# A change to a kernel

A Trainium2 kernel in raw Bass. Each change is traced through the code before it is run; then its result is given, and at the end why.

## The inputs

From the reference program:

~~~python
D_MODEL = 1024
BATCH = 1
SEQ = 4096
DEPTH = 1
DEC_BATCH = 1
DEC_SEQ = 32
PAST_LEN = 4096
CHUNK = 64
D_MIX = D_MODEL
D_A = D_MIX // 2
D_B = D_MIX - D_A
CONV_A = 3
CONV_B = 31
RMS_EPS = 1e-6
LN_EPS = 1e-5
D_IN = 4 * D_A + 3 * D_B
SPLITS = [D_A, 2 * D_A, 3 * D_A, 4 * D_A, 4 * D_A + D_B, 4 * D_A + 2 * D_B]
kernel_name = "hybrid_shortconv_conformerconv_stream_step"
_drawn_inputs = setup_inputs
def setup_inputs(seed: int = 0) -> dict:
    key = jax.random.key(seed)
    ks = jax.random.split(key, 14)
    f32 = jnp.float32
    return {
        "x_prompt": jax.random.normal(ks[0], (BATCH, SEQ, D_MODEL), f32),
        "x_sample": jax.random.normal(ks[1], (DEC_BATCH, DEC_SEQ, D_MODEL), f32),
        "state_conv_a": jax.random.normal(ks[2], (DEPTH, DEC_BATCH, CONV_A - 1, D_A), f32),
        "state_conv_b": 0.5 * jax.random.normal(ks[3], (DEPTH, DEC_BATCH, CONV_B - 1, D_B), f32),
        "norm_g": 1.0 + 0.02 * jax.random.normal(ks[4], (DEPTH, D_MODEL), f32),
        "w_in": jax.random.normal(ks[5], (DEPTH, D_MODEL, D_IN), f32) * D_MODEL ** -0.5,
        "conv_a_w": jax.random.normal(ks[6], (DEPTH, CONV_A, D_A), f32) * CONV_A ** -0.5,
        "conv_b_w": jax.random.normal(ks[7], (DEPTH, CONV_B, D_B), f32) * CONV_B ** -0.5,
        "conv_b_bias": 0.02 * jax.random.normal(ks[8], (DEPTH, D_B), f32),
        "ln_b_g": 1.0 + 0.02 * jax.random.normal(ks[9], (DEPTH, D_B), f32),
        "ln_b_b": 0.02 * jax.random.normal(ks[10], (DEPTH, D_B), f32),
        "w_out": jax.random.normal(ks[11], (DEPTH, D_MIX, D_MODEL), f32) * D_MIX ** -0.5,
        "final_norm_g": 1.0 + 0.02 * jax.random.normal(ks[12], (D_MODEL,), f32),
    }
def setup_inputs(seed=0):
    import zlib
    import numpy as np
    out = dict(_drawn_inputs(seed))
    spreads = {}
    factors = {'conv_b_bias': 6.37, 'ln_b_g': 8.0, 'ln_b_b': 8.0, 'final_norm_g': 2.888}
    for name, (base, spread) in spreads.items():
        noise = np.random.default_rng([zlib.crc32(name.encode()), seed]).standard_normal(out[name].shape)
        drawn = base * np.exp(spread * noise) if base else spread * noise
        out[name] = __import__('jax').numpy.asarray(drawn.astype(out[name].dtype))
    for name, factor in factors.items():
        out[name] = (out[name] * factor).astype(out[name].dtype)
    return out
~~~

## The kernel

This version passes the check below. Parts that the changes do not touch are left out, as marked.

~~~python
import concourse.bass as bass
from concourse import mybir
from contextlib import ExitStack
F32 = mybir.dt.float32
F32R = mybir.dt.float32r
I32 = mybir.dt.int32
ALU = mybir.AluOpType
ACT = mybir.ActivationFunctionType
P = 128
D = 1024
KC = D // P
DA = 512
JT = DA // P
SEQ, SAMPLE = 4096, 32
KA, KB = 3, 31
HA, HB = KA - 1, KB - 1
RMS_EPS, LN_EPS = 1e-6, 1e-5
RMS_SCALE = D ** -0.5
PASSES = 2
BLOCKS = 9
TB = 460
PAD = BLOCKS * TB - SEQ - SAMPLE
S0, P0 = PAD, PAD + SAMPLE
TOK = BLOCKS * TB
STAT_COLS = 4
STAT_ROWS = TB // STAT_COLS
VW = HB + SAMPLE + HB + (TB - P0)
VH = VW - TB - HB
UW = HA + TB
UH0 = UW - (HA + SAMPLE + HA + TB - P0)
ACCW = VW - HB
AC0 = ACCW - TB
TILES = [("g", 0), ("a", 0), ("g", 1), ("a", 1), ("zb", 0), ("zb", 1), ("h", 0), ("c", 0),
         ("b", 0), ("z", 0), ("h", 1), ("c", 1), ("b", 1), ("z", 1)]
SECTION = {"h": 0, "b": 1, "c": 2, "z": 3, "a": 4, "g": 5, "zb": 6}
M = len(TILES)
AT = {t: m for m, t in enumerate(TILES)}
ACT_TILES = [m for m, (k, _) in enumerate(TILES) if k in ("g", "zb", "h", "z")]
PROJ_BANKS = 7
STAT_BANK = 7
SLOT = 2 * D
LEAD = 3
EARLY = 8
def splits_at(p, i, m):
    if not isinstance(i, int):
        return None
    if p == 0 and i == 0:
        return (0, m + LEAD) if 0 <= m and m + LEAD < M else None
    if i == 0:
        return (p, EARLY + m) if 0 <= m and EARLY + m < M else None
    if i == BLOCKS - 1:
        return (p + 1, m - 2) if 2 <= m < 2 + EARLY else None
    return None
LN_AT = {"centre": 3, "square_sums": 5, "var_low": 6, "normalise": 7, "gate": 11, "b_low": 13}
TAPS = [(0, k) for k in range(13)]
_a, _b = [(1, k) for k in range(KB)], [(0, k) for k in range(13, KB)]
for _k in range(KB):
    TAPS.append(_a[_k])
    if _k < len(_b):
        TAPS.append(_b[_k])
NT = len(TAPS)
TAP_AT = {t: x for x, t in enumerate(TAPS)}
TAP_STOPS = {1: 13, 3: 22, 4: 29, 5: 36, 6: 43, 7: 45, 8: 48, 9: 50, 10: 54, 11: 57, 12: NT}
SQUARE_AT = {0: 0, 1: 1}
RSTD_AT = 7
SCALE_AT = [{8: 0, 9: 1}, {2: 0, 3: 1}]
HIGH_AT = [{10: 0, 11: 1}, {4: 0, 5: 1}]
LOW_AT = [{11: 0, 12: 1}, {5: 0, 6: 1}]
HALF = KC // 2
OB = 512
RT = OB // P
OBLOCKS = SEQ // OB
LN_OPS = 18
SAMPLE_ROWS = SEQ // P
RSQRT_SEED = 1597463007.0
def build_program(nc, A):
    ctx = ExitStack()
    with ctx:
        def sb(name, shape, dt=F32, scope=ctx):
            return scope.enter_context(nc.sbuf_tensor(name, shape, dt))
        def sb_two(name, shape, scope=ctx):
            with ExitStack() as short:
                split = sb(name, shape, F32R, short)
            return split, sb(f"{name}_f32", shape, F32, scope)
        def sem(name):
            return ctx.enter_context(nc.semaphore(name))
        conv_d = nc.dram_tensor("conv_spill", [DA, TOK], F32).ap()
        zb_d = nc.dram_tensor("zb_spill", [DA, TOK], F32).ap()
        outa_d = nc.dram_tensor("outa_spill", [DA, TOK], F32).ap()
        rstd_d = nc.dram_tensor("rstd_spill", [1, BLOCKS * P * STAT_COLS], F32).ap()
        W, W_f32 = sb_two("w_split", [P, 12 * SLOT])
        raw = sb("w_raw", [P, 2, D])
        ident = sb("ident", [P, P])
        mean_w, mean_w_f32 = sb_two("mean_w", [P, P])
        gain = sb("gain", [P, KC])
        wb = sb("conv_b_taps", [P, JT, KB])
        bias_b = sb("conv_b_bias_sb", [P, JT])
        wa = sb("conv_a_taps", [P, JT, KA])
        hist_b = sb("hist_b", [P, JT, HB])
        hist_a = sb("hist_a", [P, JT, HA])
        ln_g = sb("ln_g", [P, JT])
        ln_b = sb("ln_b", [P, JT])
        minus_half = sb("minus_half", [P, 1])
        eps = sb("rms_eps", [P, 1])
        ones = sb("ones", [P, 1])
        x_var = sb("x_mean_square_eps", [P, STAT_COLS])
        x_rs = sb("x_rstd_columns", [P, STAT_COLS])
        ssq = sb("row_mean_sq", [P, 2])
        mean_sq = sb("row_mean_sq_eps", [P, 2])
        rstd = sb("rstd", [P, 2])
        early = ExitStack()
        xT0, xT0_f32 = sb_two("xT0", [P, 2, KC, TB], early)
        spread = sb("rstd_spread", [P, TB], F32, early)
        sb("early_gap", [P, 4 * OB - TB], F32, early)
        W2 = sb("w_split_2", [P, 2 * SLOT], F32R, early)
        xT1, xT1_f32 = sb_two("xT1", [P, 2, KC, TB], early)
        xT, xT_f32 = [xT0, xT1], [xT0_f32, xT1_f32]
        v = sb("v", [P, 2, VW], F32, early)
        u = sb("u", [P, 2, UW], F32, early)
        tmp = sb("gates", [P, 2, TB], F32, early)
        acc = sb("conv_b_acc", [P, 2, ACCW], F32, early)
        szb = sb("szb", [P, TB], F32, early)
        ca = sb("conv_a_acc", [P, TB], F32, early)
        early.close()
# ... lines 125 to 131 left out
        def slot(m):
            t, n = (W, m) if m < 12 else (W2, m - 12)
            return t[:, n * SLOT:n * SLOT + D], t[:, n * SLOT + D:(n + 1) * SLOT]
        mix1, mix1_f32 = (t[:, 8 * SLOT:12 * SLOT].rearrange("p (l e t) -> p l e t", l=2, t=OB)
                          for t in (W, W_f32))
        MIX = [mix1, mix2[:, :, :, :]]
        MIX_F32 = [mix1_f32, mix2_f32[:, :, :, :]]
        ps = ctx.enter_context(nc.psum_tensor("ps", [P, 8, 512], F32))
        def x_stats(N):
            if isinstance(N, int) and N == 0:
                return ps[0:STAT_ROWS, 0:STAT_COLS, 0]
            return ps[0:STAT_ROWS, STAT_BANK, 0:STAT_COLS]
        def chunks_of(q, part, a, b):
            return xT_f32[q][:, part, a:b, :]
        def half_of(q, h, part):
            return chunks_of(q, part, HALF * h, HALF * (h + 1))
        QUARTERS = [(2 * r, 2 * r + 2) for r in range(4)]
        def out_pair(s):
            return ps[:, 2 * s:2 * s + 2, :].rearrange("p b t -> p (b t)")
        const_in = sem("const_in")
        ready0 = sem("pool_consts_ready")
# ... lines 153 to 179 left out
        gated = sem("gated_steps")
        conv_out = sem("conv_out")
        conv_out0 = sem("conv_out_sample")
        zb_out = sem("zb_out")
        outa_out = sem("outa_out")
# ... lines 185 to 209 left out
        def by_vector(c):
            return c < M * PASSES and c % 2 == 0
        def by_scalar(c):
            return LEAD <= c < M * PASSES and c % 2 == 0
        SCALED_BY_SCALAR = [c for c in range(M * PASSES) if by_scalar(c)]
        def weight_split(c):
            if by_vector(c):
                return w_lo_v, c // 2 + 1
            in_passes = M * PASSES
            return w_lo_p, c // 2 + 1 if c < in_passes else in_passes // 2 + c - in_passes + 1
        def need(eng, s, value):
            if not (isinstance(value, int) and value <= 0):
                eng.wait_ge(s, value)
        def v_count(p, i, j):
            return 20 * p + 2 * (j + 1) if first(i) else 20 * p + 3 + 2 * i + j
        STEP = {"u": (2, 1), "taps": (5, 4), "b": (7, 5), "out": (9, 6)}
        def gated_count(p, i, j, what, back=0):
            if first(i):
                return 114 * p + 9 * j + STEP[what][0] - back
            return 114 * p + 6 + 12 * i + 6 * j + STEP[what][1] - back
        def gated_count_before(p, i, j, what):
            if first(i):
                return gated_count(p - 1, BLOCKS - 1, j, what) if p else 0
            return 114 * p + 12 * i - 6 + 6 * j + STEP[what][1]
        def edge_count(p, i):
            return 21 * p + 5 if first(i) else 21 * p + 5 + 2 * i
        def first(i):
            return isinstance(i, int) and i == 0
        def run_blocks(eng, block, peeled=1):
            for p in range(PASSES):
                pairs = (BLOCKS - peeled) // 2 - 1
                for i in range(peeled):
                    block(p, i, i + BLOCKS * p, (BLOCKS * p + i) % 2)
                with eng.Fori(0, pairs) as it:
                    for o in range(2):
                        i = 2 * it + (peeled + o)
                        block(p, i, i + BLOCKS * p, (BLOCKS * p + peeled + o) % 2)
                for i in range(peeled + 2 * pairs, BLOCKS):
                    block(p, i, i + BLOCKS * p, (BLOCKS * p + i) % 2)
        def following(p, i):
            return (p + 1, 0) if isinstance(i, int) and i == BLOCKS - 1 else (p, i + 1)
        LAST = PASSES * BLOCKS - 1
        def last(n):
            return isinstance(n, int) and n == LAST
        def ln_cols(L):
            return S0 if is_last(L) else P0 + L * OB
        def ln_width(L):
            return P if is_last(L) else OB
        def run_steps(eng, step):
            for L in (0, 1):
                step(L, L % 2)
            with eng.Fori(0, (OBLOCKS - 4) // 2) as it:
                for o in range(2):
                    step(2 * it + (2 + o), o)
            for L in range(OBLOCKS - 2, OBLOCKS + 1):
                step(L, L % 2)
        def row_tiles(L):
            if is_last(L):
                return [(SAMPLE_ROWS, 0, SAMPLE)]
            return [(RT * L + r, r % 2, P) for r in range(RT)]
        def more(L, ahead):
            return not (isinstance(L, int) and L + ahead > OBLOCKS)
        def is_last(L):
            return isinstance(L, int) and L == OBLOCKS
        def ln_event(L, k):
            return LN_OPS * L + k
        block = ctx.enter_context(nc.Block())
        @block.sync
        def _(sp):
            chan = lambda t: t.rearrange("(j p) k -> p j k", p=P)
            consts = [(wb[:, :, :], chan(A["conv_b_w"])), (wa[:, :, :], chan(A["conv_a_w"])),
                      (hist_b[:, :, :], chan(A["state_conv_b"])), (hist_a[:, :, :], chan(A["state_conv_a"])),
                      (bias_b[:, :], A["conv_b_bias"]),
                      (ln_g[:, :], A["ln_b_g"]), (ln_b[:, :], A["ln_b_b"])]
            def load_x(i, q, h):
                src = A["xT"][i, :, h]
                sp.dma_start(half_of(q, h, 1), src.rearrange("p (k t) -> p k t", t=TB)).then_inc(x_in[h], 16)
            def send_rstd(i, N):
                sp.wait_ge(x_rstd, N + 1)
                dst = rstd_d[0, bass.ds(P * STAT_COLS * i, TB)].rearrange("(r c) -> r c", c=STAT_COLS)
                sp.dma_start(dst, x_rs[0:STAT_ROWS, :]).then_inc(x_rstd_out, 16)
            def spread_rstd(p, i, N):
                columns = bass.ds(P * STAT_COLS * i, TB)
                if p == 0:
                    sp.wait_ge(x_rstd_out, 16 * (N + 1))
                else:
                    sp.wait_ge(x_scaled, 2 * N)
                sp.dma_start(spread[:, :], rstd_d[:, columns].to_broadcast([P, TB])
                             ).then_inc(x_spread, 16)
            def load_w(p, m):
                c = M * p + m
                if c >= 2:
                    sp.wait_ge(*weight_split(c - 2))
                if p < PASSES:
                    k, j = TILES[m]
                    src = A["w_in"][SECTION[k] * JT + 2 * p + j]
                else:
                    src = A["w_out"][P * m:P * (m + 1), :]
                sp.dma_start(raw[:, c % 2, :], src).then_inc(w_in_s[c % 2], 16)
            def spill(dram, p, j, nj=1):
                return dram[P * (2 * p + j):P * (2 * p + j + nj), :].rearrange("(j p) t -> p j t", p=P)
            def store_conv(p, i, n):
                sp.wait_ge(taps_done, NT * n + NT)
                dst = spill(conv_d, p, 0, 2)
                if first(i):
                    sp.dma_start(dst[:, :, S0:P0], acc[:, :, 0:SAMPLE]).then_inc(conv_out0, 16)
                    sp.dma_start(dst[:, :, P0:TB], acc[:, :, AC0 + P0:]).then_inc(conv_out, 16)
                else:
                    sp.dma_start(dst[:, :, bass.ds(TB * i, TB)], acc[:, :, AC0:]).then_inc(conv_out, 16)
            def store_zb(p, i, n, j):
                sp.wait_ge(act_evac, 8 * n + 3 + j)
                sp.dma_start(spill(zb_d, p, j)[:, 0, bass.ds(TB * i, TB)], szb[:, :]).then_inc(zb_out, 16)
            def store_outa(p, i, n, j):
                sp.wait_ge(gated, gated_count(p, i, j, "out"))
                sp.dma_start(spill(outa_d, p, j)[:, 0, bass.ds(TB * i, TB)], tmp[:, 1, :]).then_inc(outa_out, 16)
            def store_states(p, i, kind):
                vs, us = (HB + SAMPLE - HB, UH0 + SAMPLE) if kind == "sample" else (VW - HB, UW - HA)
                sp.wait_ge(v_ready, v_count(p, i, 1))
                sp.dma_start(spill(A[f"new_b_{kind}"], p, 0, 2), v[:, :, vs:vs + HB]).then_inc(state_out, 16)
                sp.wait_ge(gated, gated_count(p, i, 1, "u"))
                sp.dma_start(spill(A[f"new_a_{kind}"], p, 0, 2), u[:, :, us:us + HA]).then_inc(state_out, 16)
            def load_cb(L, s):
                if not isinstance(L, int) or L >= 2:
                    sp.wait_ge(ln, ln_event(L - 2, LN_OPS))
                w = ln_width(L)
                src = conv_d.rearrange("(j p) t -> p j t", p=P)[:, :, bass.ds(ln_cols(L), w)]
                sp.dma_start(cb[s][:, :, 0:w], src).then_inc(cb_in[s], 16)
            def load_mix(L, s):
                if not isinstance(L, int) or L >= 2:
                    sp.wait_ge(out_done, RT * (L - 1))
                w = ln_width(L)
                for at, dram, arrived in ((0, outa_d, oa_in), (JT, zb_d, zt_in)):
                    if isinstance(L, int) and L == 0:
                        sp.wait_ge(projected, M * LAST + (9 if at == 0 else 10))
                    src = dram.rearrange("(j p) t -> p j t", p=P)[:, :, bass.ds(ln_cols(L), w)]
                    sp.dma_start(MIX_F32[s][:, 0, at:at + JT, 0:w], src).then_inc(arrived[s], 16)
            def proj_block(p, i, n, q):
                nxt = following(p, i)
                for m in range(-1, M):
                    w = splits_at(p, i, m + 1)
                    if w:
                        load_w(*w)
                    if m == -1 and not last(n):
                        need(sp, projected, M * n)
                        for h in range(2):
                            load_x(nxt[1], 1 - q, h)
                    if m == RSTD_AT and nxt[0] == 0:
                        send_rstd(nxt[1], n + 1)
                    if m == (-1 if nxt[0] else RSTD_AT + 1) and not last(n):
                        spread_rstd(*nxt, n + 1)
                    if m == 1 and not first(i):
                        store_conv(p, i - 1, n - 1)
                    if m == -1 and last(n):
                        sp.wait_ge(projected, M * LAST)
                        sp.wait_ge(conv_out, 16 * (LAST - 1))
                        sp.wait_ge(conv_out0, 16 * PASSES)
                        load_cb(0, 0)
                    if m == 3 and last(n):
                        load_cb(1, 1)
                        sp.dma_start(fgain[:, :], A["final_norm_g"].to_broadcast([P, D])).then_inc(fg_in, 16)
                    if m == AT["z", 0] and last(n):
                        sp.wait_ge(zb_out, 32 * (LAST + 1))
                        sp.wait_ge(outa_out, 32 * LAST)
# ... lines 373 to 375 left out
                    if m in (AT["z", 0], AT["z", 1]):
                        store_outa(p, i, n, int(m == AT["z", 1]))
                if first(i):
                    store_states(p, i, "sample")
                if isinstance(i, int) and i == BLOCKS - 1:
                    store_states(p, i, "prompt")
                    if not last(n):
                        store_conv(p, i, n)
            load_x(0, 0, 0)
# ... lines 385 to 387 left out
            load_w(0, 1)
            for dst, src in consts:
                sp.dma_start(dst, src).then_inc(const_in, 16)
            send_rstd(0, 0)
            load_w(0, 2)
            run_blocks(sp, proj_block, peeled=3)
            def rows_of(R, name):
                if isinstance(R, int) and R == SAMPLE_ROWS:
                    return A[f"{name}_sample"]
                return A[f"{name}_prompt"][bass.ds(P * R, P), :]
            def load_residual(R, s, rows):
                need(sp, h_done, R - 1)
                src = rows_of(R, "x")
                sp.dma_start(raw[0:rows, s, :], src).then_inc(res_in[s], 16)
            def store_y(R, s, rows):
                sp.wait_ge(y_done, R + 1)
                sp.dma_start(rows_of(R, "y"), hrow[0:rows, s, :]).then_inc(y_out[s], 16)
            def step(L, s):
                if isinstance(L, int) and L == 1:
                    store_conv(PASSES - 1, BLOCKS - 1, LAST)
                    sp.wait_ge(conv_out, 16 * (LAST + 1))
                if more(L, 2):
                    load_cb(L + 2, s)
                for r, (R, rs, rows) in enumerate(row_tiles(L)):
                    if not is_last(L):
                        sample = isinstance(R, int) and R + 1 == SAMPLE_ROWS
                        load_residual(R + 1, (rs + 1) % 2, SAMPLE if sample else P)
# ... lines 415 to 421 left out
            load_mix(1, 1)
            sp.wait_ge(conv_out, 16 * LAST)
            sp.wait_ge(state_out, 64 * PASSES)
            run_steps(sp, step)
# ... lines 426 to 428 left out
        def _(pool):
# ... lines 430 to 437 left out
            def row_rstd(r, rows, count):
                pool.wait_ge(h_sumsq, count)
                pool.tensor_tensor(mean_sq[0:rows, r:r + 1], ssq[0:rows, r:r + 1], eps[0:rows, :],
                                   ALU.add).then_inc(h_ms, 1)
                pool.wait_ge(h_ms, count)
                pool.tensor_tensor(rstd[0:rows, r:r + 1], mean_sq[0:rows, r:r + 1],
                                   minus_half[0:rows, :], ALU.pow).then_inc(h_rstd, 1)
            def x_sum_step(N, q, step):
                if step:
                    pool.wait_ge(x_sum, 4 * (N - 1) + step)
                else:
                    pool.wait_ge(x_sq, 2 * N + 2)
                to, of, k = [(0, 4, 2), (2, 6, 2), (0, 2, 2), (0, 1, 1)][step]
                sq = xT_f32[q][:, 0]
                pool.tensor_tensor(sq[:, to:to + k], sq[:, to:to + k], sq[:, of:of + k], ALU.add).then_inc(x_sum, 1)
            def x_row_rstd(N):
                pool.wait_ge(x_ms, N + 1)
                need(pool, x_rstd_out, 16 * N)
                pool.tensor_tensor(x_rs[0:STAT_ROWS, :], x_var[0:STAT_ROWS, :],
                                   minus_half[0:STAT_ROWS, :].to_broadcast([STAT_ROWS, STAT_COLS]),
                                   ALU.pow).then_inc(x_rstd, 1)
            def x_scale(N, q, a, b):
                pool.wait_ge(x_in[a // HALF], 16 * (N + 1))
                if isinstance(N, int) and N == 0:
                    pool.wait_ge(x_spread0, 2)
                else:
                    pool.wait_ge(x_spread, 16 * N)
                raw_x = chunks_of(q, 1, a, b)
                pool.tensor_tensor(raw_x, raw_x, spread[:, :].unsqueeze(1).to_broadcast([P, b - a, TB]),
                                   ALU.mult).then_inc(x_scaled, 1)
            def scale_w(p, m):
                c = M * p + m
                pool.wait_ge(w_in_s[c % 2], 16 * (c // 2 + 1))
                w = raw[:, c % 2, :].rearrange("p (k c) -> p k c", k=KC)
                pool.tensor_tensor(w, w, gain[:, :].unsqueeze(2).to_broadcast([P, KC, P]),
                                   ALU.mult).then_inc(w_scaled, 1)
            def weight_low(p, m):
                c = M * p + m
                pool.wait_ge(w_hi, c + 1)
                hi, lo = slot(m)
                pool.tensor_tensor(lo, raw[:, c % 2, :], hi.bitcast(F32), ALU.subtract).then_inc(w_lo_p, 1)
            def sums(L, s):
                w = ln_width(L)
                pool.wait_ge(cb_in[s], 8 * (L - s) + 16)
                if not isinstance(L, int) or L >= 1:
                    pool.wait_ge(ln, ln_event(L - 1, 16))
                pool.tensor_tensor(ta[:, :, 0:w], cb[s][:, 0:2, 0:w], cb[s][:, 2:4, 0:w],
                                   ALU.add).then_inc(ln_sum, 1)
                pool.wait_ge(ln_sum, 2 * L + 1)
                pool.tensor_tensor(ta[:, 0, 0:w], ta[:, 0, 0:w], ta[:, 1, 0:w], ALU.add).then_inc(ln_sum, 1)
            def sum_low(L):
                w = ln_width(L)
                pool.wait_ge(ln_sum_hi, L + 1)
                pool.tensor_tensor(ta_split[:, 0, 0:w], ta[:, 0, 0:w], ta_split[:, 1, 0:w].bitcast(F32),
                                   ALU.subtract).then_inc(ln_sum_lo, 1)
            def a_low(L, s):
                w = ln_width(L)
                pool.wait_ge(a_hi, L + 1)
                pool.tensor_tensor(MIX[s][:, 0, 0:JT, 0:w], MIX_F32[s][:, 0, 0:JT, 0:w],
                                   MIX[s][:, 1, 0:JT, 0:w].bitcast(F32), ALU.subtract).then_inc(a_lo, 1)
            def proj_block(p, i, n, q):
                for m in range(-1, M):
                    w = splits_at(p, i, m)
                    if w and not by_vector(M * w[0] + w[1]):
                        weight_low(*w)
                    w = splits_at(p, i, m + 1)
                    if w and w[0] < PASSES and not by_scalar(M * w[0] + w[1]):
                        scale_w(*w)
                    if not last(n):
                        if 1 <= m <= 4 and following(p, i)[0] == 0:
                            x_sum_step(n + 1, 1 - q, m - 1)
# ... lines 509 to 511 left out
                        if m in scale_at:
                            h = scale_at[m]
                            x_scale(n + 1, 1 - q, HALF * h, HALF * (h + 1))
                    if last(n) and m == 1:
                        sums(0, 0)
                        sum_low(0)
                    if last(n) and m == M - 4:
                        sums(1, 1)
                        sum_low(1)
                    if last(n) and m == M - 2:
                        a_low(0, 0)
            pool.wait_ge(gain_in, 16)
# ... lines 524 to 531 left out
            def step(L, s):
                for r, (R, rs, rows) in enumerate(row_tiles(L)):
                    row_rstd(rs, rows, R + 1)
                    if r == 0 and more(L, 1):
                        a_low(L + 1, 1 - s)
                    if r == 1 and more(L, 2):
                        sums(L + 2, s)
                        sum_low(L + 2)
            run_steps(pool, step)
        @block.scalar
        def _(act):
            def square(N, q, h):
                act.wait_ge(x_in[h], 16 * (N + 1))
                act.activation(half_of(q, h, 0), half_of(q, h, 1), ACT.Square,
                               scale=RMS_SCALE).then_inc(x_sq, 1)
            def x_mean_square(N):
                act.wait_ge(x_stat, N + 1)
                act.activation(x_var[0:STAT_ROWS, :], x_stats(N), ACT.Identity,
                               bias=eps[0:STAT_ROWS, :]).then_inc(x_ms, 1)
            def high(N, q, h):
                act.wait_ge(x_scaled, 2 * N + h + 1)
                act.activation(xT[q][:, 0, HALF * h:HALF * (h + 1), :], half_of(q, h, 1), ACT.Copy).then_inc(x_hi, 1)
            def high_first(r):
                act.wait_ge(*[(x_scaled0, 1), (x_scaled0, 2), (x_scaled, 1), (x_scaled, 2)][r])
                a, b = QUARTERS[r]
                act.activation(xT[0][:, 0, a:b, :], chunks_of(0, 1, a, b), ACT.Copy).then_inc(x_hi, 1)
# ... lines 558 to 572 left out
            def evacuate(p, i, n, q, m):
                kind, j = TILES[m]
                e = ACT_TILES.index(m)
                act.wait_ge(projected, M * n + m + 1)
                bank = ps[:, m % PROJ_BANKS, 0:TB]
                if kind == "g":
                    if j == 0:
                        need(act, gated, gated_count_before(p, i, 1, "u"))
                    else:
                        need(act, outa_out, 32 * n)
                    act.activation(tmp[:, j, :], bank, ACT.Sigmoid).then_inc(act_evac, 1)
                elif kind == "zb":
                    need(act, zb_out, 32 * n + 16 * j)
                    act.activation(szb[:, :], bank, ACT.Silu).then_inc(act_evac, 1)
                elif kind == "h":
# ... lines 588 to 598 left out
            def mixed_a_high(L, s):
                w = ln_width(L)
                act.wait_ge(oa_in[s], 8 * (L - s) + 16)
                if isinstance(L, int) and L == 0:
                    act.wait_ge(projected, M * LAST + 11)
                act.activation(MIX[s][:, 1, 0:JT, 0:w], MIX_F32[s][:, 0, 0:JT, 0:w],
                               ACT.Copy).then_inc(a_hi, 1)
            def squares(L, s):
                w = ln_width(L)
                act.wait_ge(ln, ln_event(L, 1))
                act.activation(tb[:, :, 0:w], cb[s][:, 0:2, 0:w], ACT.Square).then_inc(ln_sq, 1)
                act.wait_ge(ln_mean, L + 1)
                act.activation(ta[:, :, 0:w], cb[s][:, 2:4, 0:w], ACT.Square).then_inc(ln_sq, 1)
            def sum_high(L):
                w = ln_width(L)
                act.wait_ge(ln_sum, 2 * L + 2)
                act.activation(ta_split[:, 1, 0:w], ta[:, 0, 0:w], ACT.Copy).then_inc(ln_sum_hi, 1)
            def var_high(L):
                w = ln_width(L)
                act.wait_ge(ln, ln_event(L, 3))
                act.activation(tb_split[:, 1, 0:w], tb[:, 0, 0:w], ACT.Copy).then_inc(ln_var_hi, 1)
            def silus(L, s):
                w = ln_width(L)
                act.wait_ge(ln, ln_event(L, 16))
                for j in range(JT):
                    act.activation(cb[s][:, j, 0:w], cb[s][:, j, 0:w], ACT.Silu, scale=ln_g[:, j:j + 1],
                                   bias=ln_b[:, j:j + 1]).then_inc(ln_silu, 1)
            def mixed_b_high(L, s):
                w = ln_width(L)
                act.wait_ge(ln, ln_event(L, 17))
                if isinstance(L, int) and L == 0:
                    act.wait_ge(projected, M * LAST + 12)
                act.activation(MIX[s][:, 1, JT:, 0:w], cb[s][:, :, 0:w], ACT.Copy).then_inc(b_hi, 1)
            first_ln = {LN_AT["centre"]: [squares], LN_AT["normalise"] + 2: [silus],
                        M - 3: [mixed_a_high], M - 2: [mixed_b_high]}
            def proj_block(p, i, n, q):
                for m in range(-1, M):
                    w = splits_at(p, i, m)
                    if w:
                        weight_high(*w)
                    if m in ACT_TILES:
                        evacuate(p, i, n, q, m)
                    if last(n):
                        for what in first_ln.get(m, []):
                            what(0, 0)
                        if m in (1, M - 4):
                            sum_high(int(m > 1))
                        if m == LN_AT["square_sums"]:
                            var_high(0)
                        continue
                    nxt = following(p, i)
                    if m in SQUARE_AT and nxt[0] == 0:
                        square(n + 1, 1 - q, SQUARE_AT[m])
                    if m == RSTD_AT and nxt[0] == 0:
                        x_mean_square(n + 1)
                    if m in HIGH_AT[nxt[0]]:
                        high(n + 1, 1 - q, HIGH_AT[nxt[0]][m])
            square(0, 0, 0)
            square(0, 0, 1)
            act.wait_ge(ready0, 5)
            x_mean_square(0)
            weight_high(0, 0)
            act.wait_ge(x_spread0, 1)
            act.activation(spread[:, :], ps[:, STAT_BANK, 0:TB], ACT.Copy).then_inc(x_spread0, 1)
            weight_high(0, 1)
            for r in range(4):
                high_first(r)
            weight_high(0, 2)
            run_blocks(act, proj_block)
            def row_square(R, s, rows):
                act.wait_ge(h_done, R + 1)
                act.activation(out_pair(2)[0:rows, :], hrow[0:rows, s, :], ACT.Square, scale=RMS_SCALE,
                               accum_out=ssq[0:rows, s:s + 1]).then_inc(h_sumsq, 1)
            def step(L, s):
                for r, tile in enumerate(row_tiles(L)):
                    if r == 0 and more(L, 1):
                        squares(L + 1, 1 - s)
                        var_high(L + 1)
                    row_square(*tile)
                    if more(L, 1) and r < 3:
                        (mixed_a_high, silus, mixed_b_high)[r](L + 1, 1 - s)
                    if more(L, 2) and r == 1:
                        sum_high(L + 2)
            run_steps(act, step)
        @block.vector
        def _(dve):
            def low(N, q, h):
                dve.wait_ge(x_hi, 2 * N + h + 3)
                take_low(q, HALF * h, HALF * (h + 1))
            def take_low(q, a, b):
                dve.tensor_tensor(xT[q][:, 1, a:b, :], chunks_of(q, 1, a, b),
                                  xT[q][:, 0, a:b, :].bitcast(F32), ALU.subtract).then_inc(x_lo, 1)
            def weight_low(p, m):
                c = M * p + m
                dve.wait_ge(w_hi, c + 1)
                hi, lo = slot(m)
                dve.tensor_tensor(lo, raw[:, c % 2, :], hi.bitcast(F32), ALU.subtract).then_inc(w_lo_v, 1)
            def window_edges(p, i, n):
                need(dve, taps_done, NT * n)
                if first(i):
                    js = slice(2 * p, 2 * p + 2)
                    need(dve, state_out, 64 * p)
                    dve.tensor_copy(v[:, :, 0:HB], hist_b[:, js, :]).then_inc(edges, 1)
                    dve.memset(v[:, :, HB + SAMPLE:2 * HB + SAMPLE], 0.0).then_inc(edges, 1)
                    dve.tensor_copy(u[:, :, UH0:UH0 + HA], hist_a[:, js, :]).then_inc(edges, 1)
                    dve.memset(u[:, :, UH0 + HA + SAMPLE:P0 + HA], 0.0).then_inc(edges, 1)
                    dve.memset(u[:, :, 0:UH0], 0.0).then_inc(edges, 1)
                else:
                    dve.wait_ge(state_out, 64 * p + 32)
                    dve.tensor_copy(v[:, :, VH:VH + HB], v[:, :, VW - HB:VW]).then_inc(edges, 1)
                    dve.tensor_copy(u[:, :, 0:HA], u[:, :, UW - HA:UW]).then_inc(edges, 1)
            def make_v(p, i, n, q, j):
                if j == 0:
                    dve.wait_ge(edges, edge_count(p, i))
                dve.wait_ge(act_evac, 8 * n + 1 + j)
                dve.wait_ge(projected, M * n + AT["a", j] + 1)
                bank = AT["a", j] % PROJ_BANKS
                parts = [(HB, S0, SAMPLE), (VH + HB + P0, P0, TB - P0)] if first(i) else [(VH + HB, 0, TB)]
                for at, c, w in parts:
                    dve.tensor_tensor(v[:, j, at:at + w], ps[:, bank, c:c + w], tmp[:, j, c:c + w],
                                      ALU.mult).then_inc(v_ready, 1)
            def tap(p, i, n, x):
                j, k = TAPS[x]
                a, w = (0, ACCW) if first(i) else (AC0, TB)
                window, dst = v[:, j, a + k:a + k + w], acc[:, j, a:a + w]
                jj = 2 * p + j
                if k == 0:
                    if j == 0:
                        need(dve, conv_out, 16 * n)
                        if not first(i) or p:
                            dve.wait_ge(conv_out0, 16 * (p + (not first(i))))
                    dve.wait_ge(v_ready, v_count(p, i, j))
                    dve.tensor_scalar(dst, window, wb[:, jj, 0:1], bias_b[:, jj:jj + 1], ALU.mult,
                                      ALU.add).then_inc(taps_done, 1)
                else:
                    dve.wait_ge(taps_done, NT * n + TAP_AT[j, k - 1] + 1)
                    dve.scalar_tensor_tensor(dst, window, wb[:, jj, k:k + 1], dst, ALU.mult,
                                             ALU.add).then_inc(taps_done, 1)
            def conv_a(p, i, n, q, j):
                dve.wait_ge(act_evac, 8 * n + (5 if j == 0 else 7))
                dve.wait_ge(projected, M * n + AT["c", j] + 1)
                bank = AT["c", j] % PROJ_BANKS
                parts = [(UH0 + HA, S0, SAMPLE), (HA + P0, P0, TB - P0)] if first(i) else [(HA, 0, TB)]
                need(dve, gated, gated_count(p, i, j, "u", back=len(parts)))
                for at, c, w in parts:
                    dve.tensor_tensor(u[:, j, at:at + w], ps[:, bank, c:c + w], tmp[:, 0, c:c + w],
                                      ALU.mult).then_inc(gated, 1)
                jj = 2 * p + j
                for k in range(KA):
                    dve.wait_ge(gated, gated_count(p, i, j, "taps", back=KA - k))
                    if k == 0:
                        dve.tensor_scalar(ca[:, :], u[:, j, 0:TB], wa[:, jj, 0:1], None,
                                          ALU.mult).then_inc(gated, 1)
                    else:
                        dve.scalar_tensor_tensor(ca[:, :], u[:, j, k:k + TB], wa[:, jj, k:k + 1],
                                                 ca[:, :], ALU.mult, ALU.add).then_inc(gated, 1)
            def halves(i):
                return [(UH0, S0, SAMPLE), (P0, P0, TB - P0)] if first(i) else [(0, 0, TB)]
            def gate_b(p, i, n, q, j):
                dve.wait_ge(projected, M * n + AT["b", j] + 1)
                dve.wait_ge(gated, gated_count(p, i, j, "taps"))
                bank = AT["b", j] % PROJ_BANKS
                for a, c, w in halves(i):
                    dve.tensor_tensor(ca[:, a:a + w], ps[:, bank, c:c + w], ca[:, a:a + w],
                                      ALU.mult).then_inc(gated, 1)
            def gate_z(p, i, n, q, j):
                dve.wait_ge(act_evac, 8 * n + (6 if j == 0 else 8))
                dve.wait_ge(gated, gated_count(p, i, j, "b"))
                for a, c, w in halves(i):
                    dve.tensor_tensor(tmp[:, 1, c:c + w], ca[:, a:a + w], tmp[:, 1, c:c + w],
                                      ALU.mult).then_inc(gated, 1)
            serve = {AT["a", 0]: (make_v, 0), AT["a", 1]: (make_v, 1), AT["c", 0]: (conv_a, 0),
                     AT["b", 0]: (gate_b, 0), AT["z", 0]: (gate_z, 0), AT["c", 1]: (conv_a, 1),
                     AT["b", 1]: (gate_b, 1), AT["z", 1]: (gate_z, 1)}
            tap_stops_last = {1: 8, 3: 13, 4: 19, 5: 25, 6: 31, 7: 35, 8: 40, 9: 42, 10: 46}
            def chained(L, k, instruction):
                need(dve, ln, ln_event(L, k - 1))
                instruction().then_inc(ln, 1)
            def centre(L, s):
                w = ln_width(L)
                dve.wait_ge(ln_mean, L + 1)
                mean = ps[:, STAT_BANK, 0:w].unsqueeze(1).to_broadcast([P, JT, w])
                chained(L, 1, lambda: dve.tensor_tensor(cb[s][:, :, 0:w], cb[s][:, :, 0:w], mean, ALU.subtract))
            def square_sums(L, s):
                w = ln_width(L)
                dve.wait_ge(ln_sq, 2 * L + 2)
                chained(L, 2, lambda: dve.tensor_tensor(tb[:, :, 0:w], tb[:, :, 0:w], ta[:, :, 0:w], ALU.add))
                chained(L, 3, lambda: dve.tensor_tensor(tb[:, 0, 0:w], tb[:, 0, 0:w], tb[:, 1, 0:w], ALU.add))
            def var_low(L, s):
                w = ln_width(L)
                dve.wait_ge(ln_var_hi, L + 1)
                chained(L, 4, lambda: dve.tensor_tensor(tb_split[:, 0, 0:w], tb[:, 0, 0:w],
                                                        tb_split[:, 1, 0:w].bitcast(F32), ALU.subtract))
            def normalise(L, s):
                w = ln_width(L)
                var, y, t = ps[:, STAT_BANK, 0:w], ta[:, 0, 0:w], ta[:, 1, 0:w]
                dve.wait_ge(ln_var, L + 1)
                chained(L, 5, lambda: dve.tensor_scalar(y, var, LN_EPS, None, ALU.add))
                chained(L, 6, lambda: dve.tensor_scalar(y.bitcast(I32), y.bitcast(I32), -0.5, RSQRT_SEED,
                                                        ALU.mult, ALU.add))
                for k in range(3):
                    chained(L, 7 + 3 * k, lambda: dve.scalar_tensor_tensor(t, y, -0.5, y, ALU.mult, ALU.mult))
                    chained(L, 8 + 3 * k, lambda: dve.scalar_tensor_tensor(t, var, LN_EPS, t, ALU.add, ALU.mult))
                    chained(L, 9 + 3 * k, lambda: dve.scalar_tensor_tensor(y, t, 1.5, y, ALU.add, ALU.mult))
                yb = y.unsqueeze(1).to_broadcast([P, JT, w])
                chained(L, 16, lambda: dve.tensor_tensor(cb[s][:, :, 0:w], cb[s][:, :, 0:w], yb, ALU.mult))
            def gate(L, s):
                w = ln_width(L)
                dve.wait_ge(zt_in[s], 8 * (L - s) + 16)
                dve.wait_ge(ln_silu, 4 * L + 4)
                chained(L, 17, lambda: dve.tensor_tensor(cb[s][:, :, 0:w], cb[s][:, :, 0:w],
                                                         MIX_F32[s][:, 0, JT:, 0:w], ALU.mult))
            def b_low(L, s):
                w = ln_width(L)
                dve.wait_ge(b_hi, L + 1)
                chained(L, 18, lambda: dve.tensor_tensor(MIX[s][:, 0, JT:, 0:w], cb[s][:, :, 0:w],
                                                         MIX[s][:, 1, JT:, 0:w].bitcast(F32), ALU.subtract))
            first_ln = {LN_AT["centre"]: [centre], LN_AT["square_sums"]: [square_sums],
                        LN_AT["var_low"]: [var_low], LN_AT["normalise"]: [normalise], LN_AT["gate"]: [gate],
                        LN_AT["b_low"]: [b_low]}
            taps_left = []
            def take_taps(L, count):
                if isinstance(L, int) and L == 0:
                    for x in taps_left[:count]:
                        tap(PASSES - 1, BLOCKS - 1, LAST, x)
                    del taps_left[:count]
            def proj_block(p, i, n, q):
                done = 0
                stops = tap_stops_last if last(n) else TAP_STOPS
                window_edges(p, i, n)
                for m in range(M):
                    w = splits_at(p, i, m)
                    if w and by_vector(M * w[0] + w[1]):
                        weight_low(*w)
                    if not last(n) and m in LOW_AT[following(p, i)[0]]:
                        low(n + 1, 1 - q, LOW_AT[following(p, i)[0]][m])
                    if last(n):
                        for what in first_ln.get(m, []):
                            what(0, 0)
# ... lines 838 to 841 left out
                    done = max(done, stops.get(m, done))
                if not last(n):
                    for x in range(done, NT):
                        tap(p, i, n, x)
# ... lines 846 to 854 left out
            dve.wait_ge(x_spread0, 2)
            for a, b in QUARTERS[0:2]:
                part = chunks_of(0, 1, a, b)
                dve.tensor_tensor(part, part, spread[:, :].unsqueeze(1).to_broadcast([P, 2, TB]),
                                  ALU.mult).then_inc(x_scaled0, 1)
            for r, (a, b) in enumerate(QUARTERS):
                dve.wait_ge(x_hi, r + 1)
                take_low(0, a, b)
            weight_low(0, 2)
            dve.wait_ge(ready0, 6)
            dve.tensor_copy(mean_w[:, :], mean_w_f32[:, :]).then_inc(mean_w_ready, 1)
            dve.wait_ge(const_in, 112)
            run_blocks(dve, proj_block)
            def add_residual(R, s, rows):
                dve.wait_ge(out_done, R + 1)
                dve.wait_ge(res_in[s], 8 * (R - s) + 16)
                need(dve, y_out[s], 8 * (R - s))
                dve.tensor_tensor(hrow[0:rows, s, :], out_pair(s)[0:rows, :], raw[0:rows, s, :],
                                  ALU.add).then_inc(h_done, 1)
            def finish_rows(R, s, rows):
                dve.wait_ge(h_rstd, R + 1)
                dve.scalar_tensor_tensor(hrow[0:rows, s, :], hrow[0:rows, s, :], rstd[0:rows, s:s + 1],
                                         fgain[0:rows, :], ALU.mult, ALU.mult).then_inc(y_done, 1)
            def step(L, s):
                tiles = row_tiles(L)
                n1, o = not is_last(L), 1 - s
                if n1:
                    centre(L + 1, o)
                take_taps(L, 3)
                if not (isinstance(L, int) and L == 0):
                    finish_rows(RT * L - 1, (RT - 1) % 2, P)
                if n1:
                    square_sums(L + 1, o)
                take_taps(L, 1)
                if n1:
                    var_low(L + 1, o)
                add_residual(*tiles[0])
                if n1:
                    normalise(L + 1, o)
                    finish_rows(*tiles[0])
                take_taps(L, 4)
                if len(tiles) > 1:
                    add_residual(*tiles[1])
                if n1:
                    gate(L + 1, o)
                if len(tiles) > 1:
                    finish_rows(*tiles[1])
                take_taps(L, 4)
                if len(tiles) > 1:
                    add_residual(*tiles[2])
                if n1:
                    b_low(L + 1, o)
                if len(tiles) > 1:
                    finish_rows(*tiles[2])
                take_taps(L, NT)
                if len(tiles) > 1:
                    add_residual(*tiles[3])
                if not n1:
                    finish_rows(*tiles[0])
            dve.wait_ge(fg_in, 16)
            run_steps(dve, step)
        @block.tensor
        def _(pe):
            def split_product(out, terms, start=True, stop=True):
                mm = None
                for x, (ahi, alo, bhi, blo) in enumerate(terms):
                    pe.matmul(out, ahi, bhi, start=(start and x == 0), stop=False)
                    pe.matmul(out, ahi, blo, start=False, stop=False)
                    mm = pe.matmul(out, alo, bhi, start=False, stop=(stop and x == len(terms) - 1))
                return mm
            def x_statistics(N, q):
                if isinstance(N, int) and N == 0:
                    terms = [(0, x_sum0, 2), (HALF, x_sum0, 4)]
                else:
                    terms = [(0, x_sum, 4 * N)]
                sq = xT_f32[q][:, 0].rearrange("p k (r c) -> p k c r", c=STAT_COLS)
                for k, s, count in terms:
                    pe.wait_ge(s, count)
                    for c in range(STAT_COLS):
                        mm = pe.matmul(x_stats(N)[:, c:c + 1], sq[:, k, c, :], ones[:, :],
                                       start=(k == 0), stop=(k == terms[-1][0]))
                mm.then_inc(x_stat, 1)
            def project(p, i, n, q, m):
                if first(i):
                    pe.wait_ge(*weight_split(M * p + m))
                b = (m - PROJ_BANKS) % M
                kind, j = TILES[b]
                if m < PROJ_BANKS:
                    if b in ACT_TILES:
                        need(pe, act_evac, 8 * (n - 1) + ACT_TILES.index(b) + 1)
                    else:
                        need(pe, gated, gated_count_before(p, i, j, "u" if kind == "c" else "b"))
                elif b in ACT_TILES:
                    pe.wait_ge(act_evac, 8 * n + ACT_TILES.index(b) + 1)
                elif kind == "a":
                    pe.wait_ge(v_ready, v_count(p, i, j))
                else:
                    pe.wait_ge(gated, gated_count(p, i, j, "u" if kind == "c" else "b"))
                hi, lo = slot(m)
                x = xT[q]
                begins = isinstance(n, int) and n == 0
                parts = QUARTERS if begins else [(0, HALF), (HALF, KC)]
                for h, (a, b) in enumerate(parts):
                    if m == 0:
                        pe.wait_ge(x_lo, h + 1 if begins else 2 * n + h + 3)
                    mm = split_product(ps[:, m % PROJ_BANKS, 0:TB],
                                       [(hi[:, P * k:P * (k + 1)], lo[:, P * k:P * (k + 1)],
                                         x[:, 0, k, :], x[:, 1, k, :])
                                        for k in range(a, b)], a == 0, b == KC)
                mm.then_inc(projected, 1)
            def channel_mean(L, split, done):
                w, dst = ln_width(L), ps[:, STAT_BANK, :]
                pe.matmul(dst[:, 0:w], mean_w[:, :], split[:, 1, 0:w], start=True, stop=False)
                pe.matmul(dst[:, 0:w], mean_w[:, :], split[:, 0, 0:w], start=False, stop=True).then_inc(done, 1)
            def mean(L):
                pe.wait_ge(ln_sum_lo, L + 1)
                channel_mean(L, ta_split, ln_mean)
            def var(L):
                pe.wait_ge(ln, ln_event(L, 4))
                channel_mean(L, tb_split, ln_var)
            def proj_block(p, i, n, q):
                for m in range(M):
                    if m == RSTD_AT and not last(n) and following(p, i)[0] == 0:
                        x_statistics(n + 1, 1 - q)
                    if last(n) and m == LN_AT["centre"]:
                        pe.wait_ge(mean_w_ready, 1)
                        mean(0)
                    if last(n) and m == LN_AT["normalise"]:
                        var(0)
                    project(p, i, n, q, m)
            pe.wait_ge(ready0, 6)
            x_statistics(0, 0)
            pe.wait_ge(x_rstd, 1)
            to = ps[:, STAT_BANK, 0:TB].rearrange("p (r c) -> p c r", c=STAT_COLS)
            for c in range(STAT_COLS):
                mm = pe.matmul(to[:, c, :], x_rs[0:STAT_ROWS, c:c + 1].to_broadcast([STAT_ROWS, P]),
                               ident[0:STAT_ROWS, 0:STAT_ROWS], start=True, stop=True)
            mm.then_inc(x_spread0, 1)
            run_blocks(pe, proj_block)
            def rows_out(L, s, r, R, rs):
                pe.wait_ge(a_lo, L + 1)
                pe.wait_ge(ln, ln_event(L, LN_OPS))
                need(pe, h_done, R - 1)
                mx = MIX[s]
                for half_d in range(2):
                    cols = slice(512 * half_d, 512 * half_d + 512)
                    terms = []
                    for e in range(KC):
                        hi, lo = slot(e)
                        terms.append((mx[:, 1, e, P * r:P * (r + 1)], mx[:, 0, e, P * r:P * (r + 1)],
                                      hi[:, cols], lo[:, cols]))
                    mm = split_product(ps[:, 2 * rs + half_d, :], terms)
                mm.then_inc(out_done, 1)
            def step(L, s):
                n1 = not is_last(L)
                if n1:
                    mean(L + 1)
                for r, (R, rs, _) in enumerate(row_tiles(L)):
                    rows_out(L, s, r, R, rs)
                    if n1 and r == 0:
                        var(L + 1)
            pe.wait_ge(act_evac, 8 * LAST + ACT_TILES.index(AT["h", 1]) + 1)
            pe.wait_ge(gated, gated_count(1, BLOCKS - 1, 0, "b"))
            pe.wait_ge(*weight_split(M * PASSES + KC - 1))
            run_steps(pe, step)
def kernel(**inputs):
    import numpy as _np
    import concourse.bacc as _bacc
    from concourse import mybir as _mybir
    from concourse.bass_utils import run_bass_kernel_spmd as _run
    c = _np.ascontiguousarray
# ... lines 1026 to 1054 left out
    for name, a in arrays.items():
        feed[f"in_{name}"] = a
        A[name] = nc.dram_tensor(f"in_{name}", a.shape, _mybir.dt.from_np(a.dtype), kind="ExternalInput").ap()
    for name, shape in outs.items():
        A[name] = nc.dram_tensor(f"out_{name}", shape, F32, kind="ExternalOutput").ap()
# ... lines 1060 to 1065 left out
~~~

## The check

Each version is built for the chip and then run in the instruction-level simulator with its race detector on. The run must end, and the outputs must be finite and agree with the reference within bounds. A version can fail by a data race, a semaphore race, a deadlock, NaN or inf, wrong values, a read of memory that it has not written, or a refusal by the build. The simulator fills memory that was never written with NaN and refuses most reads of bytes that still belong to an earlier tile.

## Change 1, to the kernel above

~~~diff
--- before.py
+++ after.py
@@ -36,7 +36,8 @@
 M = len(TILES)
 AT = {t: m for m, t in enumerate(TILES)}
 ACT_TILES = [m for m, (k, _) in enumerate(TILES) if k in ("g", "zb", "h", "z")]
-PROJ_BANKS = 7
+PROJ_BANKS = 5
+ACC_BANK = 5
 STAT_BANK = 7
 SLOT = 2 * D
 LEAD = 3
@@ -720,19 +721,21 @@
             def tap(p, i, n, x):
                 j, k = TAPS[x]
                 a, w = (0, ACCW) if first(i) else (AC0, TB)
-                window, dst = v[:, j, a + k:a + k + w], acc[:, j, a:a + w]
+                window, held = v[:, j, a + k:a + k + w], acc[:, j, a:a + w]
+                part = held if last(n) else ps[:, ACC_BANK + j, a:a + w]
                 jj = 2 * p + j
+                if k == (0 if last(n) else KB - 1):
+                    need(dve, conv_out, 16 * n)
+                    if not first(i) or p:
+                        dve.wait_ge(conv_out0, 16 * (p + (not first(i))))
                 if k == 0:
-                    if j == 0:
-                        need(dve, conv_out, 16 * n)
-                        if not first(i) or p:
-                            dve.wait_ge(conv_out0, 16 * (p + (not first(i))))
                     dve.wait_ge(v_ready, v_count(p, i, j))
-                    dve.tensor_scalar(dst, window, wb[:, jj, 0:1], bias_b[:, jj:jj + 1], ALU.mult,
+                    dve.tensor_scalar(part, window, wb[:, jj, 0:1], bias_b[:, jj:jj + 1], ALU.mult,
                                       ALU.add).then_inc(taps_done, 1)
                 else:
+                    dst = held if k == KB - 1 else part
                     dve.wait_ge(taps_done, NT * n + TAP_AT[j, k - 1] + 1)
-                    dve.scalar_tensor_tensor(dst, window, wb[:, jj, k:k + 1], dst, ALU.mult,
+                    dve.scalar_tensor_tensor(dst, window, wb[:, jj, k:k + 1], part, ALU.mult,
                                              ALU.add).then_inc(taps_done, 1)
             def conv_a(p, i, n, q, j):
                 dve.wait_ge(act_evac, 8 * n + (5 if j == 0 else 7))
@@ -937,7 +940,7 @@
             def project(p, i, n, q, m):
                 if first(i):
                     pe.wait_ge(*weight_split(M * p + m))
-                b = (m - PROJ_BANKS) % M
+                b = m - PROJ_BANKS if m >= PROJ_BANKS else max(range(m, M, PROJ_BANKS))
                 kind, j = TILES[b]
                 if m < PROJ_BANKS:
                     if b in ACT_TILES:
~~~

### Trace

1. The diff, hunk by hunk.
   - Constants: `PROJ_BANKS` goes from 7 to 5, and `ACC_BANK = 5` is new. Projection tiles use PSUM banks 0-4, the tap accumulators banks 5 and 6, and `STAT_BANK` stays 7.
   - `tap`: except in the last block, taps 0-29 accumulate in `ps[:, ACC_BANK + j, a:a + w]` and tap 30 writes SBUF `acc`. The `conv_out` and `conv_out0` waits move from (j=0, k=0) to k=30 for both j. In the last block they stay at k=0, now for both j.
   - `project`: the index `b` of the tile that last held the bank has a new formula.

2. Shapes. PAD = 9*460 - 4128 = 12, so P0 = 44 and VW = 30+32+30+416 = 508. ACCW = 478 and AC0 = 18. A first block covers columns 0-477 of a bank, the others 18-477. Both lie inside 512 fp32 columns, so each accumulator stays in one bank.

3. Operand legality. `tensor_scalar(part, window, ...)` reads `v` and SBUF pointer scalars and writes fp32 to PSUM. `scalar_tensor_tensor(dst, window, wb, part, ...)` has one PSUM tensor input. The Trainium skill's PSUM page allows VectorE 4-byte writes and at most one PSUM tensor input, and both forms keep to that. Tap 0 writes the whole range that later taps read, so no unwritten word is read.

4. Is `b` right? For m = 0..4, `max(range(m, M, 5))` gives 10, 11, 12, 13, 9: h1, c1, b1, z1, z0 of the previous block. For m = 5..13, b = 0..8 of the same block: g0, a0, g1, a1, zb0, zb1, h0, c0, b0. Each shares its bank with m. The old `(m - PROJ_BANKS) % M` would have given 9..13, a wrong map with 5 banks, so the new formula is needed and is correct.

5. The waits for these. `ACT_TILES` is [0,2,4,5,6,9,10,13]. At n=0 the previous-block values are -1 (b=10), 0 (b=13) and -2 (b=9), skipped by `need`. At n=1 bank 0 waits for act_evac 7, bank 3 for 8, bank 4 for 6. Bank 1 waits on `gated_count_before(..., "u")`: at i=1, j=1 that is 12-6+6+1 = 13, where c1's u in the first block ends at 11. Bank 2 waits for 17, where gate_b j=1 ends at 16. Both are later than necessary and below the block's 18. A middle trip, p=0, i=5: "u" before is 60-6+6+1 = 61, and `gated_count` at i=4 gives 6+48+6+1 = 61, exact. Within a block, m=6 and m=8 wait on `v_ready`, m=12 on "u" of c0, m=13 on "b" of b0. Tile kind a never occurs as a previous-block holder, so the `else` arm is sound.

6. Can the shorter bank distance close a cycle? In block n, PE m=6 needs make_v(0) (DVE m=1), m=8 needs make_v(1) (DVE m=3), m=12 needs conv_a(0) (DVE m=7), and m=13 needs gate_b(0) (DVE m=8). Each served tile was projected earlier than its requester. PE m=2 of the next block waits on gated 17 or later at i=1, which comes from gate_z j=1; that needs z1 from the previous block only. In the last block `var(0)` at PE m=7 needs `var_low` at DVE m=6, which needs projections only through a1. `normalise` precedes conv_a(0) at DVE m=7 and waits on `var(0)`, issued before PE project 7. PE m=11 needs only h0's evacuation. The printed waits give no cycle. The hidden parts of `evacuate`, `proj_block` and `weight_high` are not judged.

7. The moved waits. Taps 0-29 no longer touch `acc`, so `store_conv(n-1)` may still be reading it. (0,30) is at index 48 and (1,30) at 61; each waits for `conv_out` 16n before writing `held`. For a non-first block `conv_out0` waits for 16*(p+1), for p=1 first 16, for p=0 first none. One `conv_out` increment of 16 arrives per block, and block n's store waits for `taps_done` NT*n+NT, so two such stores are never in flight together. SP issues `store_conv(n-1)` at m=1, well before it needs this block's taps; in the first block of pass 1 the store was issued at the end of the preceding block. The count cannot be met by a wrong store.

8. Reuse of banks 5 and 6 between blocks. `window_edges` has `need(dve, taps_done, NT * n)`, so every read of the accumulators from block n-1 has completed before tap 0 of block n. Within a block each tap waits for `TAP_AT[j, k - 1] + 1`, covering read after write. No PE or ACT access reaches banks 5 and 6 during projection: statistics use bank 7, and N=0 statistics use banks 0-3.

9. The last block. `last(n)` is true for n=17, which is peeled (pairs = 3, Fori covers i=1..6, then 7 and 8). There `part = held`, so the taps left for the output phase through `take_taps` use SBUF. That matters because `row_square` writes `out_pair(2)`, banks 4 and 5. Its bank 5 was last read by DVE in block 16; DVE itself waited for `taps_done` at 17*NT before any `h_done`, and ACT waits for `h_done`. Bank 4 last held z0 (m=9), evacuated by ACT; DVE's `gate_z` j=0 waited for that evacuation before any `h_done`, and ACT waits for `h_done`.

10. Suspicion: the waits before `run_steps(pe, step)` were written for 7 banks. They cover h1's evacuation and gate_b j=0. The final holders are now bank 0 h1, bank 1 c1, bank 2 b1, bank 3 z1. `rows_out` R=0 writes banks 0 and 1. Bank 0 is covered by the h1 wait. For bank 1, `conv_a` j=1 waits for its own u increment before its first convolution, and `b_low`, at DVE m=13, comes later; R=0 waits for `ln_event(0, 18)`. That closes R=0.

11. R=1 writes banks 2 and 3, and `need(pe, h_done, R - 1)` is need 0, no wait. Is anything else between? After r=0 the PE runs `var(1)`, which waits for ln 18+4 = 22. That increment is `var_low(1)` in DVE's step 0, after gate_z j=1 of block 17. `gate_z` waits for act_evac 8*17+8 (z1 read out of bank 3) and for gated "b" of j=1 (bank 2 read). So ln 22 carries both orders to the PE before R=1. The suspicion ends here, through an indirect chain. R=2 needs h_done 1.

12. Values. The arithmetic, order and fp32 storage of taps are unchanged; only the location differs. Tap 30 combines PSUM and window into `acc`, the range `store_conv` reads. `channel_mean` and statistics keep bank 7.

13. Weighing. The riskiest new access is R=1's matmul into banks 2 and 3, whose stale pre-phase waits do not cover it; `pe.wait_ge(ln, ln_event(L, 4))` in `var(1)`, behind gate_z's waits, does. The next is tap 30 into `acc`, closed by the moved `conv_out` waits. No fault was found in the printed lines; the forecast is a pass.

Verdict before the run: it passes the check (chance of passing: 88 in 100).

### Result

The version passed the check. It also gave the right result on a Trainium2 chip.

## Why change 1 passed

A near version failed with a data race:

~~~text
PsumBankConflict: PSUM bank conflict (core 0): PE WRITE(ps) and the earlier DVE READ(ps) both use PSUM bank 2, partitions 0-31, and nothing orders them: the earlier instruction is DVE instruction #102 and engine PE is only synchronized with DVE instructions through #100.
Prior Instruction I-2495 : DVE TensorTensor out=[dt.float32@conv_a_acc_set+44:[[460, 128], [1, 416]]] in=[dt.float32@ps_set+1068:[[4096, 128], [1, 416]], dt.float32@conv_a_acc_set+44:[[460, 128], [1, 416]]] op=AluOpType.mult  update:S[gated_steps]++1
[cut]
~~~

From that version to this one:

~~~diff
--- before.py
+++ after.py
@@ -941,5 +941,5 @@
                 if first(i):
                     pe.wait_ge(*weight_split(M * p + m))
-                b = (m - PROJ_BANKS) % M
+                b = m - PROJ_BANKS if m >= PROJ_BANKS else max(range(m, M, PROJ_BANKS))
                 kind, j = TILES[b]
                 if m < PROJ_BANKS:
~~~

The riskiest place is the `project` wait for a bank's previous reader. With 7 banks, `(m - PROJ_BANKS) % M` was right because 14 tiles are exactly two rounds. With 5, the last holders of banks 0 to 4 are tiles 10, 11, 12, 13, 9, which is what `max(range(m, M, PROJ_BANKS))` returns.

The near version keeps the modulo and gets 9 to 13. For m = 2 it takes tile 11, `("c", 1)`, and waits for the "u" count; bank 2's last holder is tile 12, `("b", 1)`, read by `gate_b`. The message fits: `ps_set+1068` is 2 * 512 + 44, bank 2 from column 44, width 416, `mult` with `conv_a_acc`. That is the second half of `gate_b` in a first block, likely pass 0. In pass 0 at i = 1 the near wait is gated 13, while that read is gated 16. The passing version waits for 17.

The deciding rule, from the message and the Trainium skill's PSUM page, is that two engines on one bank and quadrant must be ordered.

The moved `need(dve, conv_out, 16 * n)` still precedes tap 30, the first write to `acc` outside the last block.

The trace in hindsight. The forecast was right. Steps 4 and 5 decided it, and their tile map and counts recount correctly, 17 against 16 for bank 2 included.

Step 6 is false in one place: `var_low` "needs projections only through a1". It waits for `ln_var_hi`, and ACT issues `var_high` at m = 5 after evacuating zb1, so projections through zb1 are needed. PE issues that before `var(0)` at m = 7, so no cycle follows.

Step 6 also places `normalise` before `conv_a` within DVE m = 7, which rests partly on left-out lines of `proj_block`. The pass settles the deadlock doubt and, in the simulator, the doubt of steps 10 and 11 about banks 1 to 3 at the output phase.

To carry over. When a change alters the number of PSUM banks that tiles rotate through, recompute for each bank which tile held it last across the block boundary, since a modulo formula may hold only when the tile count is a multiple of the bank count. Then check that the wait names that tile's reader.
